# A change to a kernel

A Trainium2 kernel in raw Bass. Each change is traced through the code before it is run; then its result is given, and at the end why.

## The inputs

From the reference program:

~~~python
D_MODEL = 1024
BATCH = 1
SEQ = 512
DEPTH = 2
N_MIXERS = 2
SB_HEADS = 16
SB_HEAD_DIM = D_MODEL // SB_HEADS
Q_BLOCK = 128
D_RNN = (D_MODEL * 5) // 4
LRU_BLOCKS = 10
LRU_BLOCK_W = D_RNN // LRU_BLOCKS
CONV_W = 4
LRU_C = 8.0
D_FF = ((8 * D_MODEL // 3 + 127) // 128) * 128
N_SUB = 3
MACARON_W = 0.5
EPS = 1e-6
N_SB_LAYERS = (DEPTH + 1) // 2
N_LRU_LAYERS = DEPTH // 2
HEAD_DIM = 64
ROPE_THETA = 10000.0
RMS_EPS = 1e-6
N_BRANCH = 3
A_HEADS = 6
A_WIDTH = A_HEADS * HEAD_DIM
A_BLOCK = 256
A_TOPK = 3
A_QCHUNK = 32
B_HEADS = 6
B_WIDTH = B_HEADS * HEAD_DIM
B_KV_DIM = HEAD_DIM
B_TOPK = 256
B_IDX_HEADS = 4
B_IDX_DIM = HEAD_DIM
B_QCHUNK = 128
C_GROUPS = ((128, 1), (512, 4), (2048, 16))
C_SLOTS = 4
C_HEADS = C_SLOTS * len(C_GROUPS)
C_WIDTH = C_SLOTS * HEAD_DIM
C_BLOCK = 128
IN_WIDTH = sum(IN_SPLITS)
IN_OFFSETS = tuple(int(o) for o in np.cumsum(IN_SPLITS)[:-1])
_drawn_inputs = setup_inputs
def setup_inputs(seed=0):
    out = dict(first_inputs(seed))
    for name, value in second_inputs(seed + 1).items():
        if name != "x":
            out[name + "_2"] = value
    return out
def setup_inputs(seed=0):
    import zlib
    import numpy as np
    out = dict(_drawn_inputs(seed))
    spreads = {}
    factors = {'lru_b_r': 5.628, 'norm_g_2': 5.272, 'final_norm_g_2': 2.808}
    for name, (base, spread) in spreads.items():
        noise = np.random.default_rng([zlib.crc32(name.encode()), seed]).standard_normal(out[name].shape)
        drawn = base * np.exp(spread * noise) if base else spread * noise
        out[name] = jnp.asarray(drawn.astype(out[name].dtype))
    for name, factor in factors.items():
        out[name] = (out[name] * factor).astype(out[name].dtype)
    return out
~~~

## The kernel

This version passes the check below. Parts that the changes do not touch are left out, as marked.

~~~python
from contextlib import ExitStack
import numpy as np
import concourse.bass as bass
from concourse import mybir
F32 = mybir.dt.float32
F32R = mybir.dt.float32r
ALU = mybir.AluOpType
ACT = mybir.ActivationFunctionType
AX = mybir.AxisListType
P = 128
MASKED = -1.0e30
NOT_CAUSAL = -3.0e38
PICKED = -3.4e38
PICKED_BELOW = -3.2e38
ENGINES = ("PE", "ACT", "DVE", "POOL")
COMBOS = ((0, 0), (0, 1), (1, 0))
# ... lines 17 to 21 left out
        self.engine, self.steps, self.count, self.passed, self.newest = engine, steps, {}, {}, (None, 0)
    def up(self, sem, *step, by=1):
        n = self.count[id(sem)] = self.count.get(id(sem), 0) + by
        self.newest = (sem, n)
        if step:
            self.steps[step] = (sem, n)
        return sem, by
    def mark(self, *step):
        self.steps[step] = self.newest
    def wait_ge(self, sem, value):
        if value > self.passed.get(id(sem), 0):
            self.passed[id(sem)] = value
            self.engine.wait_ge(sem, value)
def build(nc, t, out):
    S, D = t["x"].shape[1:]
    KD = D // P
    NT = S // P
    FF = t["ffn_w_down"].shape[2]
    RNN = t["lru_w_out"].shape[1]
    NB = RNN // P
    HD = 64
    PANEL = 2 * P
    RAW = KD * PANEL
    SCALE = HD ** -0.5
    EPS = 1e-6
    HT = NT // 2
    TRI = S * (NT + 1) // 2
    ROW_AT = {3: 0, 2: 512, 0: 896, 1: 1024}
    COL_AT = {0: 0, 1: 512, 3: 896, 2: 1024}
    HALF = (slice(0, S // 2), slice(S // 2, S))
    with ExitStack() as ctx:
        def sb(name, shape, dt=F32):
            return ctx.enter_context(nc.sbuf_tensor(name, shape, dt))
# ... lines 55 to 57 left out
        H = (sb("h_high", [P, KD, S], F32R), sb("h_low", [P, KD, S], F32R))
        with nc.sbuf_tensor("y_plain", [P, 2, KD, S], F32) as y_plain:
            pass
        Y = (sb("y_high", [P, KD, S], F32R), sb("y_low", [P, KD, S], F32R))
        NRAW, NW = 4, 3
        raw, w_low = [], []
        for i in range(NRAW):
            with nc.sbuf_tensor(f"raw{i}", [P, RAW], F32) as r:
                raw.append(r)
            w_low.append(sb(f"w_low{i}", [P, RAW], F32R))
# ... lines 68 to 75 stand in the diff
        mod_acc = sb("mod_acc", [P, D])
        inv = sb("inv", [P, S])
# ... lines 78 to 84 stand in the diff
        psum = ctx.enter_context(nc.psum_tensor("psum", [P, 8, 512], F32))
        flat = psum[:, :, :].rearrange("p b c -> p (b c)")
        s_product, s_turn, s_attend, s_sums = (sem(n) for n in ("product_summed", "transposed", "attention_summed", "column_sums"))
        s_high, s_taken, s_square, s_act = (sem(n) for n in ("w_high_cast", "psum_taken", "normed_act", "activated"))
        s_low, s_gemv, s_norm, s_vec = (sem(n) for n in ("w_low_left", "mod_summed", "normed_dve", "vector_done"))
        s_plow, s_const, s_pool = (sem(n) for n in ("w_low_left_pool", "constants_made", "pool_done"))
# ... lines 91 to 93 left out
        steps, base_of = {}, {}
        counting = [True]
        def at(*step):
            return steps.get(step, (None, 0)) if counting[0] else steps[step]
        def fence(q, name):
            for engine in ENGINES:
                q.wait_ge(*at("past", name, engine))
        def tiles(first, *shape):
            n = int(np.prod(shape))
            assert first + n <= AREA, (first, n)
            a = area[:, first:first + n]
            if len(shape) == 2:
                a = a.rearrange("p (a b) -> p a b", a=shape[0])
            return a
# ... lines 108 to 125 left out
            IN[name] = off
            off += n
# ... lines 128 to 135 stand in the diff
        MERGED = ((0, 3), (3, 6), (6, 8))
        IN_HEADS = ((("b_q", 0), 256), (("b_q", 256), 256), (("b_g", 0), 256), (("b_g", 256), 128), (("c_q", 0), 256), (("c_k", 0), 256),
                    (("c_v", 0), 256), (("c_q", 256), 256), (("c_k", 256), 256), (("c_v", 256), 256), (("c_q", 512), 256),
                    (("c_k", 512), 256), (("c_v", 512), 256), (("m_g", 0), 256), (("m_g", D), 256), (("c_g", 0), 256), (("m_g", 2 * D), 256))
        panels, number = [], {}
        def piece(src, k, first=0):
            return first, src.shape[1] * k, k, src.rearrange("(k p) n -> p k n", p=P)
        NC = D // PANEL
        unmixed = set()
        def panel(stage, what, pieces, low="DVE"):
            number[stage, *what] = len(panels)
            panels.append(((stage, *what), pieces, low))
        def first_panels(stage, parts):
            for (what, pieces), low in zip(parts, ("POOL", "DVE")):
                unmixed.add(len(panels))
                panel(stage, what, pieces, low)
        def back_panels(stage, row0, w, nk, last=True):
# ... lines 153 to 156 left out
        def ffn_panels(stage):
            layer, which = FFN[stage]
            w = t["ffn_w_gu"][layer, which]
            for row, nk in ROWS_OF_FF:
                for c0 in range(row, row + nk, 2):
                    parts = [((name, c0), [piece(w[:, part + c0 * P:part + c0 * P + PANEL], KD)]) for part, name in ((0, "gate"), (FF, "up"))]
# ... lines 163 to 165 left out
                    for what, pieces in parts:
                        panel(stage, what, pieces)
                back_panels(stage, row, t["ffn_w_down"][layer, which], nk, row + nk == FF // P)
# ... lines 169 to 183 stand in the diff
            w = t["lru_w_in"][0]
            for n0 in range(0, NB, 2):
                parts = [((name, n0), [piece(w[:, part + n0 * P:part + n0 * P + PANEL], KD)]) for part, name in ((0, "gate"), (RNN, "x"))]
# ... lines 187 to 242 left out
        def w_views(stage, *what):
            i = number[stage, *what]
            n = sum(p[1] for p in panels[i][1])
            return i, (w_high[i % NW], w_low[raw_at[raw_of["w", i]]]), n
        AFTER = {"f0": "sb", "sb": "f1", "f1": "f2", "f2": "lru", "lru": "f3", "f3": "h0", "h0": "h1", "h1": "end2"}
# ... lines 248 to 251 left out
        def first_bank(name, p):
            return pair_of(name, 1 + p)
# ... lines 254 to 273 left out
        stats = [small[:, 80:96], small[:, 60:76]]
        spread_from = [inv, mod_acc]
# ... lines 276 to 284 stand in the diff
        lru_rr, lru_ii, lru_aa, lru_th = (tiles(o + 2 * S * (4 + i), 2, S) for i in range(4))
        lru_pad = tiles(o + 16 * S, 2, S + 3)
# ... lines 287 to 388 left out
        def tensor(q):
# ... lines 390 to 394 left out
            def take_pair():
                b = only[0]
                if b is None:
                    b = 2 * (turn_of[0] % 4)
                    turn_of[0] += 1
                for bank in (b, b + 1):
                    wait_free(bank)
                return b
            def wait_free(bank):
                for step in free[bank]:
                    q.wait_ge(*at(*step))
            def free_pair(b, *done):
                free[b] = free[b + 1] = list(done)
# ... lines 408 to 428 left out
            def take(i):
                turn()
                split_to(ahead_of(i))
            def wait_panel(i):
                q.wait_ge(*at("w_high", i))
                q.wait_ge(*at("w_low", i))
# ... lines 435 to 472 left out
            def h_ready(name):
                return lambda k, h: (("h_high", name, k, h), ("h_low", name, k, h))
            def y_ready(name):
                return lambda k, h: (("y_high", name, k), ("y_low", name, k))
# ... lines 477 to 494 left out
            def first_products(stage):
                for h in range(2):
                    for p, what in enumerate(FIRST[stage]):
# ... lines 498 to 507 left out
                        for at_ in range(2 * KD):
# ... lines 509 to 511 left out
                            for a, b in COMBOS:
# ... lines 513 to 517 left out
                                else:
                                    m = at_ % 2
                                    mm = e.matmul(psum[:, base + m, HALF[h]], wv[a][:, k, m * P:(m + 1) * P], H[b][:, k, HALF[h]], start=first, stop=last)
# ... lines 521 to 524 left out
                                    broadcast(stage, 1)
                        if h:
# ... lines 527 to 533 stand in the diff
                        b = product((stage, "back", row0, c), X, x_ready, ks, PANEL)
                        free_pair(b, ("x_added", stage, row0, 2 * c + 1, 1))
                    return
                q.mark("past", ("norm", to_norm), "PE")
                turn()
                base_of["passage", to_norm] = 0 if to_norm in ("h0", "h1") else turn_of[0] % 4
# ... lines 540 to 546 stand in the diff
                    for c in HALVES:
                        key, bank = (stage, "back", row0, c), back_bank(to_norm, c, h)
                        i, w, total = w_views(*key)
                        split_to(beyond_back(stage, row0, c + 2 * h + 1))
                        wait_free(bank)
                        wv = [x[:, :total].rearrange("p (k n) -> p k n", n=PANEL) for x in w]
# ... lines 553 to 572 left out
            def ffn(stage):
                for row, nk in ROWS_OF_FF:
                    for c0 in range(row, row + nk, 2):
# ... lines 576 to 584 left out
                        free_pair(bu, ("gated", stage, c0 + 1))
                    last = row + nk == FF // P
# ... lines 587 to 653 stand in the diff
                    if n0 == 0:
                        first_products(stage)
# ... lines 656 to 947 left out
        def scalar(q):
# ... lines 949 to 959 left out
            def take(key):
                split_to(ahead_of(number[key]))
            def taken_product(key):
                q.wait_ge(*at("product", *key))
                b = base_of.get(key, 0)
                return psum[:, b:b + 2, :]
# ... lines 966 to 1005 left out
            def first_products(stage):
                i = number[stage, *FIRST[stage][0]]
                if stage == "f0":
                    apply(stage, 0)
                    split_to(i + 1)
                else:
                    apply(stage, 0, 5)
                    spread(stage, 1)
                    split_to(i + 2)
                apply(stage, 1)
                split_to(i + 3)
            def split_high(stage, j, k, src, *after):
                for step in after:
                    q.wait_ge(*at(*step))
                e.copy(Y[0][:, k, :], src).then_inc(*q.up(s_act, "y_high", stage, j))
# ... lines 1021 to 1039 left out
            def ffn(stage):
                n = 0
                for row, nk in ROWS_OF_FF:
                    for c0 in range(row, row + nk, 2):
# ... lines 1044 to 1050 left out
                        for m in range(2):
# ... lines 1052 to 1054 left out
                            e.activation(ffn_silu[n % 4], taken_product(gate)[:, m, :], ACT.Silu).then_inc(*q.up(s_taken, "silu", stage, n))
                            if row and m == 0 and c0 == row:
                                q.wait_ge(*at("product", stage, "back", row - KD, NC - 1))
# ... lines 1058 to 1062 left out
            def decay():
                e0, lam = small[:, 16:16 + NB], v("lru_lambda", 0, NB)
                q.wait_ge(*at("vec"))
                e.activation(e0, lam, ACT.Abs).then_inc(*q.up(s_act))
                q.wait_ge(*q.newest)
# ... lines 1068 to 1119 stand in the diff
                def project_in(n0, between=None):
                    gate, x, s = (stage, "gate", n0), (stage, "x", n0), n0 // 2 % 2
# ... lines 1122 to 1131 left out
                    e.activation(lru_gelu[s], taken_product(gate), ACT.Gelu_apprx_tanh).then_inc(*q.up(s_taken, "gelu", n0))
# ... lines 1133 to 1183 left out
            def hybrid(layer):
# ... lines 1185 to 1343 left out
                for j in range(KD):
                    q.wait_ge(*at("merged", stage, j // 2))
                    e.copy(H[0][:, j, :], L.merged[:, j, :]).then_inc(*q.up(s_act, "merged_high", stage, j))
                project_back(stage, 0, AFTER[stage])
            q.wait_ge(*at("tables_turned"))
# ... lines 1349 to 1354 stand in the diff
                e.copy(xT[:, j, :], psum[:, b + j % 2, :]).then_inc(*q.up(s_act, "x_first", j))
                q.mark("x", "f0", j, 0)
# ... lines 1357 to 1379 left out
        def vector(q):
            e = q.engine
            stream, late = [0], [None]
            def turn():
                if late[0] is None:
                    return
                layer, sub, part = late[0]
                late[0] = None
                b, o = base_of.get(("mod", layer, sub, part), 0), (3 * sub + part) * KD
                q.wait_ge(*at("mod_turned", layer, sub, part))
                q.wait_ge(*at("vec"))
                e.tensor_tensor(mods[layer][:, o:o + KD], psum[:, b, 0:KD], v(f"mod_b{layer}", o, KD), ALU.add).then_inc(
                    *q.up(s_vec, "mod", layer, sub, part))
# ... lines 1393 to 1421 left out
            def take(key):
                turn()
                split_to(ahead_of(number[key]))
            def taken_product(key):
                q.wait_ge(*at("product", *key))
                b = base_of.get(key, 0)
                return psum[:, b:b + 2, :]
# ... lines 1429 to 1515 left out
                    e.scalar_tensor_tensor(scaled_tile(name, j), xT[:, j, hs], gain_of(name, j), spread_inv[name == "h0"], ALU.mult, ALU.mult).then_inc(
                        *q.up(s_norm, "scaled", name, h, j))
# ... lines 1518 to 1547 left out
            def split_low(stage, j, k, src, high=None):
                q.wait_ge(*at("y_high", stage, j))
                e.tensor_tensor(Y[1][:, k, :], src, Y[0][:, k, :].bitcast(F32), ALU.subtract).then_inc(*q.up(s_vec, "y_low", stage, j))
# ... lines 1551 to 1631 left out
            def decay():
# ... lines 1633 to 1644 left out
                e.tensor_scalar(p0, s2, 1.0 / (2 * TERMS - 1), 1.0 / (2 * TERMS - 3), ALU.mult, ALU.add).then_inc(*q.up(s_vec))
                for i in range(TERMS - 3, -1, -1):
# ... lines 1647 to 1649 left out
                    e.tensor_scalar(p0, p0, 1.0 / (2 * i + 1), None, ALU.add).then_inc(*q.up(s_vec))
# ... lines 1651 to 1654 left out
                e.scalar_tensor_tensor(p0, p0, 2.0, s2, ALU.mult, ALU.add).then_inc(*q.up(s_vec))
                q.wait_ge(*q.newest)
# ... lines 1657 to 1688 stand in the diff
                def project_in(n0, between=None):
                    gate, x, xc = (stage, "gate", n0), (stage, "x", n0), lru_xc[n0 // 2 % 2]
# ... lines 1691 to 1739 left out
            def hybrid(layer):
# ... lines 1741 to 1787 left out
                def some(k):
                    for n in rounds[:k]:
                        row, m8 = L.score[:, ROW_AT[n]:ROW_AT[n] + P * (n + 1)], L.best[:, 8 * n:8 * n + 8]
                        q.wait_ge(*at("index_masked", stage))
                        q.wait_ge(*picked.get(n, (None, 0)))
# ... lines 1793 to 1797 left out
                def select():
                    some(len(rounds))
                    for n in range(1, NT):
# ... lines 1801 to 1807 stand in the diff
                rope_rest("a_q", 256)
                take((stage, "a_k", 128))
# ... lines 1810 to 1813 left out
                q.wait_ge(*at("gate_sigmoid", stage, "a_v", 256))
                e.tensor_tensor(L.ag[:, 0, :], L.ag[:, 0, :], taken_product((stage, "a_v", 256))[:, 1, :], ALU.mult).then_inc(
# ... lines 1816 to 1819 left out
                q.mark("past", (stage, "heads_begin"), "DVE")
                beside = {0: lambda: some(6), 1: lambda: some(6), 2: lambda: some(6), 3: lambda: some(6), 5: select}
# ... lines 1822 to 1828 stand in the diff
                def row_max(i):
                    buf, m0, width = L.SS[i % 3], 16 * (i % 3), L.width(i)
                    mask, made = mask_of(i)
                    fence(q, (stage, "heads_begin"))
                    q.wait_ge(*at("scores", stage, i))
# ... lines 1834 to 1838 left out
                    e.scalar_tensor_tensor(buf[:, 0:width], flat[:, 0:width], SCALE, mask[:, 0:width], ALU.mult, ALU.add).then_inc(
# ... lines 1840 to 1842 left out
                    for a, b, n in L.rows(i):
                        e.tensor_reduce(L.stat[:, o:o + n], buf[:, a:b].rearrange("p (n c) -> p n c", n=n), AX.X, ALU.max).then_inc(*q.up(s_vec))
# ... lines 1845 to 1984 left out
        def gpsimd(q):
# ... lines 1986 to 1994 left out
            def take(key):
                split_to(ahead_of(number[key]))
            def first_products(stage):
                split_to(number[stage, *FIRST[stage][0]] + 3)
            def project_back(stage, row0, to_norm=None):
                if not to_norm:
                    for c in range(NC):
                        take((stage, "back", row0, c))
                    return
                q.mark("past", ("norm", to_norm), "POOL")
                split_to(beyond_back(stage, row0, NC + 1))
            def ffn(stage):
                for row, nk in ROWS_OF_FF:
                    for c0 in range(row, row + nk, 2):
# ... lines 2009 to 2011 left out
                        else:
                            first_products(stage)
                            q.mark("past", (stage, "area"), "POOL")
# ... lines 2015 to 2047 stand in the diff
                def second(n0):
                    q.wait_ge(*at("lru_is", n0 + 1))
                    q.wait_ge(*at("conv", n0 + 1))
                    e.tensor_tensor(lru_ii, lru_ii, lru_xc[n0 // 2 % 2], ALU.mult).then_inc(*q.up(s_pool, "lru_ix", n0))
                    q.wait_ge(*at("lru_scan", n0 + 1))
                    q.wait_ge(*at("gelu", n0))
                    e.tensor_tensor(lru_rr, lru_rr, lru_gelu[n0 // 2 % 2], ALU.mult).then_inc(*q.up(s_pool, "lru_gated", n0))
# ... lines 2055 to 2073 left out
            def hybrid(layer):
# ... lines 2075 to 2142 left out
                e.memset(sel, 1.0).then_inc(*q.up(s_pool))
                q.wait_ge(*q.newest)
                e.affine_select(out=sel, in_=sel, pattern=[[P, 2], [1, P]], compare_op=ALU.is_ge, fill=0.0, base=0, channel_multiplier=-HD).then_inc(
                    *q.up(s_pool))
                q.wait_ge(*q.newest)
                e.affine_select(out=sel, in_=sel, pattern=[[-P, 2], [-1, P]], compare_op=ALU.is_gt, fill=0.0, base=HD, channel_multiplier=HD).then_inc(
# ... lines 2149 to 2154 left out
                            take((stage, "m_g", b * D + jj * PANEL))
                    take((stage, "branches", jj))
# ... lines 2157 to 2174 stand in the diff
            ffn("f0")
            stick_breaking()
# ... lines 2177 to 2182 left out
        def sync(q):
# ... lines 2184 to 2203 left out
            def take(key):
                split_to(ahead_of(number[key]))
            def first_products(stage):
                split_to(number[stage, *FIRST[stage][0]] + 1)
            def project_back(stage, row0, last=True):
                if last:
                    split_to(beyond_back(stage, row0, NC + 1))
                    return
                for c in range(NC):
                    take((stage, "back", row0, c))
            def ffn(stage):
                for row, nk in ROWS_OF_FF:
                    for c0 in range(row, row + nk, 2):
# ... lines 2217 to 2219 left out
                        else:
                            first_products(stage)
# ... lines 2222 to 2231 stand in the diff
                for n0 in range(0, NB, 2):
                    if n0:
# ... lines 2234 to 2366 left out
~~~

## The check

Each version is built for the chip and then run in the instruction-level simulator with its race detector on. The run must end, and the outputs must be finite and agree with the reference within bounds. A version can fail by a data race, a semaphore race, a deadlock, NaN or inf, wrong values, a read of memory that it has not written, or a refusal by the build. The simulator fills memory that was never written with NaN and refuses most reads of bytes that still belong to an earlier tile.

## Change 1, to the kernel above

~~~diff
--- before.py
+++ after.py
@@ -68,8 +68,7 @@
         w_high = [sb(f"w_high{i}", [P, RAW], F32R) for i in range(NW)]
         ident = sb("ident", [P, P])
         ones = sb("ones", [P, P])
-        neg_tri = sb("neg_tri", [P, P])
-        neg_ones = sb("neg_ones", [P, P])
+        neg_parts = sb("neg_parts", [P, 2, P], F32R)
         causal = sb("causal", [P, TRI])
         rope_c = sb("rope_c", [P, S])
         rope_s = sb("rope_s", [P, S])
@@ -78,7 +77,10 @@
         vec = sb("vec", [P, 336])
         small = sb("small", [P, 96])
         AREA = 13312
+        with nc.sbuf_tensor("before_parts", [P, 12 * S], F32), nc.sbuf_tensor("sb_parts", [P, 4, TRI], F32R) as sb_parts:
+            pass
         area = sb("area", [P, AREA])
+        neg_tri, neg_ones = area[:, 24 * S:24 * S + P], area[:, 24 * S + P:24 * S + 2 * P]
         mods = [sb(f"mod{i}", [P, 9 * KD]) for i in range(2)]
         gain_in = sb("gain_in", [P, KD])
         gain_out = sb("gain_out", [P, KD])
@@ -128,8 +130,11 @@
         FFN = {"f0": (0, 0), "f1": (0, 1), "f2": (1, 0), "f3": (1, 1)}
         ROWS_OF_FF = [(row, min(KD, FF // P - row)) for row in range(0, FF // P, KD)]
         EARLY = NB - KD
-        SB_ORDER = ((0, 0), (1, 0), (0, 2), (1, 2), (2, 0), (2, 2))
-        FIRST = {"sb": ((0, 0, 0), (1, 0, 0)), "lru": (("gate", 0), ("x", 0)), "h0": (("i_q", 0), ("a_v", 0)), "h1": (("i_q", 0), ("a_v", 0))}
+        UNITS, PAIRS = KD // 2, KD
+        SB_BESIDE = {2 * u: [(2, u)] for u in range(UNITS)}
+        SB_BESIDE.update({2 * u + 1: [(0, u + 1), (1, u + 1)] for u in range(UNITS - 1)})
+        COL_OF = (COL_AT, {2: 0, 0: 256, 1: 768, 3: 1152})
+        FIRST = {"sb": ((0, 0), (1, 0)), "lru": (("gate", 0), ("x", 0)), "h0": (("i_q", 0), ("a_v", 0)), "h1": (("i_q", 0), ("a_v", 0))}
         FIRST.update({stage: (("gate", 0), ("up", 0)) for stage in FFN})
         HALVES = (1, 2, 3)
         BACK_BANK = ((0, 1, 2), (0, 3, 2))
@@ -169,15 +174,13 @@
         def plan():
             ffn_panels("f0")
             w = t["sb_w_qkv"][0]
-            for g in range(2):
-                parts = []
-                for part, c0 in SB_ORDER:
-                    o = part * D + (4 * g + c0) * P
-                    parts.append(((part, g, c0), [piece(w[:, o:o + PANEL], KD)]))
-                if g == 0:
-                    first_panels("sb", parts[0:2])
-                for what, pieces in parts[2 * (1 - g):]:
-                    panel("sb", what, pieces)
+            def unit(part, u):
+                o = part * D + u * PANEL
+                return (part, u), [piece(w[:, o:o + PANEL], KD)]
+            first_panels("sb", [unit(0, 0), unit(1, 0)])
+            for pair in range(PAIRS):
+                for part, u in SB_BESIDE.get(pair, ()):
+                    panel("sb", *unit(part, u))
             back_panels("sb", 0, t["sb_w_o"][0], KD)
             ffn_panels("f1")
             ffn_panels("f2")
@@ -276,9 +279,11 @@
         x_rows, t_rows = tiles(0, NT, D), tiles(NT * D, len(groups), P)
         ffn_silu = [tiles((6 + i) * S, S) for i in range(4)]
         ffn_gated = [tiles((10 + i) * S, S) for i in range(4)]
-        sb_q, sb_k, sb_v = (tiles(4 * S * i, 4, S) for i in range(3))
-        sb_tmp = [tiles(12 * S + TRI * i, TRI) for i in range(3)]
-        sb_sp = [tiles(12 * S + TRI * (3 + i), TRI) for i in range(2)]
+        sb_q, sb_k, sb_v = ([tiles(2 * S * (2 * i + j), 2, S) for j in range(2)] for i in range(3))
+        sb_v = [a.rearrange("p a b -> p (a b)").rearrange("p (t c) -> p t c", t=NT) for a in sb_v]
+        sb_sp = [tiles(12 * S + TRI * x, TRI) for x in range(2)]
+        sb_low, sb_high = ([sb_parts[:, 2 * i + x, :] for x in range(2)] for i in range(2))
+        sb_w = [tiles(12 * S + TRI * 4, TRI), causal[:, :]]
         lru_wr, lru_wi = (tiles(2 * S + RNN * i, NB, P) for i in range(2))
         o = 2 * S + 2 * RNN
         lru_gelu, lru_xc = ([tiles(o + 2 * S * (2 * i + j), 2, S) for j in range(2)] for i in range(2))
@@ -527,7 +532,7 @@
                             mm.then_inc(*q.up(s_product, "product", *key))
                             q.mark("w_done", i)
                 turn_of[0] = 0 if stage in ("h0", "h1") else pair_of(stage, 3) // 2
-            def project_back(stage, X, x_ready, row0, nk, first=0, to_norm=None):
+            def project_back(stage, X, x_ready, row0, nk, first=0, to_norm=None, begun=False):
                 ks = [(first + i) % KD for i in range(nk)]
                 if not to_norm:
                     for c in range(NC):
@@ -540,7 +545,8 @@
                 for c in range(NC):
                     if c not in HALVES:
                         only[0] = pair_of(to_norm, c)
-                        product((stage, "back", row0, c), X, x_ready, ks, PANEL)
+                        if not begun:
+                            product((stage, "back", row0, c), X, x_ready, ks, PANEL)
                         free_pair(only[0], ("x_added", stage, row0, 2 * c + 1, 1))
                 only[0] = None
                 for h in range(2):
@@ -587,67 +593,106 @@
                     project_back(stage, Y, lambda k, h: (("y_high", stage, row + k), ("y_low", stage, row + k)), row, nk,
                                  to_norm=AFTER[stage] if last else None)
             def stick_breaking():
-                stage = "sb"
-                for g in range(2):
-                    q.mark("past", (stage, g), "PE")
-                    if g == 0:
-                        first_products(stage)
-                        q.mark("past", (stage, g), "PE")
-                        for p, what in enumerate(FIRST[stage]):
-                            free_pair(first_bank(stage, p), ("qkv", stage, *what))
-                    for part, c0 in SB_ORDER[2 * (1 - g):]:
-                        key = (stage, part, g, c0)
-                        if part < 2:
-                            b = product(key, H, h_ready(stage), range(KD), PANEL)
-                        else:
-                            b = product_tokens(key, H, h_ready(stage), PANEL)
-                        free_pair(b, ("qkv", *key))
-                    for bank in range(8):
-                        wait_free(bank)
-                    def scores(h):
-                        s, ti, r0 = h % 2, h // 2, (h % 2) * HD
-                        if h > 1:
-                            q.wait_ge(*at("sb_weighed", g, h - 2))
-                        q.wait_ge(*at("qkv", stage, 0, g, ti // 2 * 2))
-                        q.wait_ge(*at("qkv", stage, 1, g, ti // 2 * 2))
-                        for i in range(NT):
-                            o = s * 1536 + COL_AT[i]
-                            m = e.matmul(flat[:, o:o + S - P * i], sb_k[r0:r0 + HD, ti, i * P:(i + 1) * P], sb_q[r0:r0 + HD, ti, i * P:S],
-                                         start=(i != 3), stop=True, skip_group_check=True)
-                        m.then_inc(*q.up(s_attend, "sb_scores", g, h))
-                    def weigh(h):
-                        s = h % 2
-                        q.wait_ge(*at("sb_masked", g, h))
-                        q.wait_ge(*at("sb_keep", g, h))
-                        for i in range(NT):
+                stage, hr = "sb", h_ready("sb")
+                first_products(stage)
+                q.mark("past", (stage, "area"), "PE")
+                for i, what in enumerate(FIRST[stage]):
+                    free_pair(first_bank(stage, i), ("qkv", *what))
+                only[0] = 6
+                def beside(part, u):
+                    key = (stage, part, u)
+                    b = product_tokens(key, H, hr, PANEL) if part == 2 else product(key, H, hr, range(KD), PANEL)
+                    free_pair(b, ("qkv", part, u))
+                def scores(p):
+                    u, ti = p // 2, p % 2
+                    q.wait_ge(*at("qkv", 0, u))
+                    q.wait_ge(*at("qkv", 1, u))
+                    if p:
+                        q.wait_ge(*at("sb_weighed", p - 1, 0))
+                    for x, i in ((0, 0), (1, 0), (0, 2), (1, 1), (0, 1), (1, 3), (0, 3), (1, 2)):
+                        if p and (x, i) == (1, 0):
+                            q.wait_ge(*at("sb_weighed", p - 1, 1))
+                        if (x, i) == (1, 2):
+                            q.wait_ge(*at("sb_scored", p))
+                        r0, o = x * HD, x * TRI + COL_OF[x][i]
+                        m = e.matmul(flat[:, o:o + S - P * i], sb_k[u % 2][r0:r0 + HD, ti, i * P:(i + 1) * P], sb_q[u % 2][r0:r0 + HD, ti, i * P:S],
+                                     start=(i < 2 or (x, i) == (0, 2)), stop=True, skip_group_check=True)
+                        if (x, i) == (0, 2):
+                            m.then_inc(*q.up(s_attend, "sb_scored", p))
+                    m.then_inc(*q.up(s_attend, "sb_scores", p))
+                def weigh(p):
+                    q.wait_ge(*at("neg_parts"))
+                    q.wait_ge(*at("sb_keep", p, 1))
+                    for x in range(2):
+                        parts = (sb_high[x], sb_low[x])
+                        blocks = [(0, i) for i in range(NT)] + [(1, i) for i in range(NT)] if x == 0 else [(0, 2), (1, 2)] + [
+                            (part, i) for part in range(2) for i in (0, 1, 3)]
+                        for part, i in blocks:
+                            q.wait_ge(*at("sb_high" if part == 0 else "sb_low", p, x))
                             for j in range(i, NT):
-                                o = s * 1536 + COL_AT[i] + P * (j - i)
-                                m = e.matmul(flat[:, o:o + S - P * j], neg_tri[:, :] if i == j else neg_ones[:, :],
-                                             sb_sp[s][:, COL_AT[j]:COL_AT[j] + S - P * j], start=False, stop=True, skip_group_check=True)
-                        m.then_inc(*q.up(s_attend, "sb_later", g, h))
-                    def values(h):
-                        ti, r0, ob = h // 2, (h % 2) * HD, 6 + h // 2 % 2
-                        q.wait_ge(*at("sb_zeroed", g, h))
-                        q.wait_ge(*at("qkv", stage, 2, g, ti // 2 * 2))
-                        if ti > 1:
-                            for low in ("y_high", "y_low"):
-                                q.wait_ge(*at(low, stage, 4 * g + ti - 2))
-                        for i in range(NT):
-                            m = e.matmul(psum[r0:r0 + HD, ob, i * P:S], sb_v[:, i, ti * P + r0:ti * P + r0 + HD],
-                                         sb_tmp[h % 3][:, COL_AT[i]:COL_AT[i] + S - P * i], start=(i == 0), stop=(i == NT - 1), skip_group_check=True)
-                        m.then_inc(*q.up(s_attend, "sb_out", g, h))
-                    scores(0)
-                    for h in range(10):
-                        if h >= 2:
-                            values(h - 2)
-                        if h + 1 < 8:
-                            scores(h + 1)
-                        if h < 8:
-                            weigh(h)
-                    for bank in range(8):
-                        free[bank] = [("past", (stage, "heads", g), x) for x in ENGINES]
-                    q.mark("past", (stage, "heads", g), "PE")
-                project_back(stage, Y, y_ready(stage), 0, KD, to_norm=AFTER[stage])
+                                o, c = x * TRI + COL_OF[x][i] + P * (j - i), COL_OF[x][j]
+                                m = e.matmul(flat[:, o:o + S - P * j], neg_parts[:, 0 if i == j else 1, :], parts[part][:, c:c + S - P * j],
+                                             start=False, stop=True, skip_group_check=True)
+                            if x and (part, i) == (1, 2):
+                                m.then_inc(*q.up(s_attend, "sb_shared", p))
+                        m.then_inc(*q.up(s_attend, "sb_later", p, x))
+                def values(p):
+                    u, ti, out_bank = p // 2, p % 2, 5
+                    for x in range(2):
+                        q.wait_ge(*at("sb_zeroed", p, x))
+                    q.wait_ge(*at("qkv", 2, u))
+                    if p:
+                        q.wait_ge(*at("y_high", stage, p - 1))
+                        q.wait_ge(*at("y_low", stage, p - 1))
+                    else:
+                        wait_free(out_bank)
+                    for i in range(NT):
+                        for x in range(2):
+                            c, r0 = COL_OF[x][i], x * HD
+                            m = e.matmul(psum[r0:r0 + HD, out_bank, i * P:S], sb_v[u % 2][:, i, ti * P + r0:ti * P + r0 + HD], sb_w[x][:, c:c + S - P * i],
+                                         start=(i == 0), stop=(i == NT - 1), skip_group_check=True)
+                    m.then_inc(*q.up(s_attend, "sb_out", p))
+                for bank in range(5):
+                    wait_free(bank)
+                scores(0)
+                for p in range(PAIRS):
+                    for part, u in SB_BESIDE.get(p, ()):
+                        beside(part, u)
+                    if p == PAIRS - 1:
+                        begin_back(stage, 0, KD - 2)
+                    if p:
+                        values(p - 1)
+                    weigh(p)
+                    if p + 1 < PAIRS:
+                        scores(p + 1)
+                begin_back(stage, KD - 2, KD - 1)
+                values(PAIRS - 1)
+                begin_back(stage, KD - 1, KD)
+                for bank in range(5):
+                    free[bank] = [("sb_weighed", PAIRS - 1, x) for x in range(2)]
+                free[5] = [("y_low", stage, PAIRS - 1)]
+                only[0] = None
+                turn_of[0] = 3
+                q.mark("past", (stage, "heads"), "PE")
+                project_back(stage, Y, y_ready(stage), 0, KD, to_norm=AFTER[stage], begun=True)
+            def begin_back(stage, k0, k1):
+                key = (stage, "back", 0, 0)
+                i, w, total = w_views(*key)
+                if k0 == 0:
+                    take(i)
+                    base_of[key] = take_pair()
+                wv = [x[:, :total].rearrange("p (k n) -> p k n", n=PANEL) for x in w]
+                wait_panel(i)
+                for k in range(k0, k1):
+                    q.wait_ge(*at("y_high", stage, k))
+                    q.wait_ge(*at("y_low", stage, k))
+                    for m in range(2):
+                        for a, b in COMBOS:
+                            mm = e.matmul(psum[:, base_of[key] + m, :], wv[a][:, k, m * P:(m + 1) * P], Y[b][:, k, :],
+                                          start=(k == 0 and (a, b) == COMBOS[0]), stop=(k == KD - 1 and (a, b) == COMBOS[-1]))
+                if k1 == KD:
+                    mm.then_inc(*q.up(s_product, "product", *key))
+                    q.mark("w_done", i)
             def rglru():
                 stage = "lru"
                 def project_in(n0):
@@ -1068,52 +1113,55 @@
                 e.activation(e0, e0, ACT.Exp, scale=-1.0).then_inc(*q.up(s_act, "decay_exp"))
             def stick_breaking():
                 stage = "sb"
-                for g in range(2):
-                    q.mark("past", (stage, g), "ACT")
-                    if g == 0:
-                        first_products(stage)
-                        q.mark("past", (stage, g), "ACT")
-                    for part, c0 in SB_ORDER:
-                        key = (stage, part, g, c0)
-                        if key in number:
-                            take(key)
-                        if part < 2:
-                            fence(q, (stage, g))
-                            e.mul((sb_q, sb_k)[part][:, c0:c0 + 2, :], taken_product(key), SCALE if part == 0 else 1.0).then_inc(
-                                *q.up(s_taken, "qkv", *key))
-                            continue
-                        q.wait_ge(*at("product", *key))
-                        b = base_of.get(key, 0)
-                        view = flat[:, b * 512:(b + 2) * 512].rearrange("p (t c) -> p t c", c=PANEL)
-                        e.copy(sb_v[:, :, c0 * P:c0 * P + PANEL], view).then_inc(*q.up(s_taken, "qkv", *key))
-                    e.preload_act_table_set("natural_log_exp_and_others")
-                    def scores(h):
-                        tmp, z = sb_tmp[h % 3], flat[:, h % 2 * 1536:h % 2 * 1536 + TRI]
-                        q.wait_ge(*at("sb_scores", g, h))
-                        if h >= 3:
-                            q.wait_ge(*at("sb_out", g, h - 3))
-                        e.activation(tmp, z, ACT.Abs).then_inc(*q.up(s_act))
+                first_products(stage)
+                q.mark("past", (stage, "area"), "ACT")
+                fence(q, (stage, "area"))
+                def kept(part, u):
+                    key = (stage, part, u)
+                    q.wait_ge(*at("product", *key))
+                    if u > 1:
+                        q.wait_ge(*at("sb_out" if part == 2 else "sb_scores", 2 * u - 3))
+                    if part < 2:
+                        e.mul((sb_q, sb_k)[part][u % 2], taken_product(key), SCALE if part == 0 else 1.0).then_inc(*q.up(s_taken, "qkv", part, u))
+                        return
+                    b = base_of.get(key, 0)
+                    e.copy(sb_v[u % 2], flat[:, b * 512:(b + 2) * 512].rearrange("p (t c) -> p t c", c=PANEL)).then_inc(*q.up(s_taken, "qkv", part, u))
+                for what in FIRST[stage]:
+                    kept(*what)
+                e.preload_act_table_set("natural_log_exp_and_others")
+                for p in range(PAIRS):
+                    for x in range(2):
+                        q.wait_ge(*at("sb_scores", p))
+                        if p:
+                            q.wait_ge(*at("sb_later", p - 1, x))
+                        e.activation(sb_sp[x], flat[:, x * TRI:(x + 1) * TRI], ACT.Abs).then_inc(*q.up(s_act, "sb_size", p, x))
+                    for x in range(2):
+                        q.wait_ge(*at("sb_size", p, x))
+                        e.activation(sb_sp[x], sb_sp[x], ACT.Exp, scale=-1.0).then_inc(*q.up(s_act))
                         q.wait_ge(*q.newest)
-                        e.activation(tmp, tmp, ACT.Exp, scale=-1.0).then_inc(*q.up(s_act))
-                        q.wait_ge(*q.newest)
-                        e.activation(tmp, tmp, ACT.Ln, bias=1.0).then_inc(*q.up(s_act, "sb_log", g, h))
-                    def weigh(h):
-                        q.wait_ge(*at("sb_later", g, h))
-                        q.wait_ge(*at("sb_keep", g, h))
-                        e.activation(sb_tmp[h % 3], flat[:, h % 2 * 1536:h % 2 * 1536 + TRI], ACT.Exp).then_inc(*q.up(s_act, "sb_weighed", g, h))
-                    def values(h):
-                        if h % 2:
-                            ti = h // 2
-                            split_high(stage, 4 * g + ti, 4 * g + ti, psum[:, 6 + ti % 2, :], ("sb_out", g, h))
-                    scores(0)
-                    for h in range(10):
-                        if h >= 2:
-                            values(h - 2)
-                        if h + 1 < 8:
-                            scores(h + 1)
-                        if h < 8:
-                            weigh(h)
-                    q.mark("past", (stage, "heads", g), "ACT")
+                        e.activation(sb_sp[x], sb_sp[x], ACT.Ln, bias=1.0).then_inc(*q.up(s_act, "sb_log", p, x))
+                    for x in range(2):
+                        q.wait_ge(*at("sb_masked", p, x))
+                        if p:
+                            q.wait_ge(*at("sb_later", p - 1, x))
+                        e.copy(sb_high[x], sb_sp[x]).then_inc(*q.up(s_act, "sb_high", p, x))
+                    for part, u in SB_BESIDE.get(p, ()):
+                        take((stage, part, u))
+                        kept(part, u)
+                    if p == PAIRS - 1:
+                        take((stage, "back", 0, 0))
+                    if p:
+                        split_high(stage, p - 1, p - 1, psum[:, 5, :], ("sb_out", p - 1))
+                    for x in range(2):
+                        q.wait_ge(*at("sb_later", p, x))
+                        q.wait_ge(*at("sb_shared", p))
+                        if p:
+                            q.wait_ge(*at("sb_out", p - 1))
+                        else:
+                            q.wait_ge(*at("past", "consts", "POOL"))
+                        e.activation(sb_w[x], flat[:, x * TRI:(x + 1) * TRI], ACT.Exp).then_inc(*q.up(s_act, "sb_weighed", p, x))
+                split_high(stage, PAIRS - 1, PAIRS - 1, psum[:, 5, :], ("sb_out", PAIRS - 1))
+                q.mark("past", (stage, "heads"), "ACT")
                 project_back(stage, 0, AFTER[stage])
             def rglru():
                 stage = "lru"
@@ -1349,6 +1397,9 @@
             e.copy(vec[:, 0:n_vec], psum[:, 0, 0:n_vec]).then_inc(*q.up(s_act, "vec"))
             q.wait_ge(*q.newest)
             e.activation(v("c_act", 0, KD), v("c", 0, KD), ACT.Silu).then_inc(*q.up(s_act, "c_act"))
+            q.wait_ge(*at("past", "consts", "POOL"))
+            for i, a in enumerate((neg_tri, neg_ones)):
+                e.copy(neg_parts[:, i, :], a).then_inc(*q.up(s_act, "neg_parts"))
             for j in range(KD):
                 q.wait_ge(*at("x_turned", j))
                 b = base_of.get(("x_turned", j // 2 * 2), 0)
@@ -1657,32 +1708,29 @@
                 e.tensor_scalar(dec, p0, -8.0, None, ALU.mult).then_inc(*q.up(s_vec, "decay"))
             def stick_breaking():
                 stage = "sb"
-                for g in range(2):
-                    q.mark("past", (stage, g), "DVE")
-                    if g == 0:
-                        first_products(stage)
-                        q.mark("past", (stage, g), "DVE")
-                    for part, c0 in SB_ORDER:
-                        if (stage, part, g, c0) in number:
-                            take((stage, part, g, c0))
-                    def scores(h):
-                        q.wait_ge(*at("sb_log", g, h))
-                        if h >= 2:
-                            q.wait_ge(*at("sb_later", g, h - 2))
-                        e.scalar_tensor_tensor(sb_sp[h % 2], flat[:, h % 2 * 1536:h % 2 * 1536 + TRI], 0.0, sb_tmp[h % 3], ALU.max, ALU.add).then_inc(
-                            *q.up(s_vec, "sb_keep", g, h))
-                    def values(h):
-                        if h % 2:
-                            ti = h // 2
-                            split_low(stage, 4 * g + ti, 4 * g + ti, psum[:, 6 + ti % 2, :])
-                    scores(0)
-                    for h in range(10):
-                        if h >= 2:
-                            values(h - 2)
-                        if h + 1 < 8:
-                            scores(h + 1)
-                    q.mark("past", (stage, "heads", g), "DVE")
+                first_products(stage)
+                q.mark("past", (stage, "area"), "DVE")
+                fence(q, (stage, "area"))
+                for p in range(PAIRS):
+                    turn()
+                    for x in range(2):
+                        z = flat[:, x * TRI:(x + 1) * TRI]
+                        q.wait_ge(*at("sb_log", p, x))
+                        q.wait_ge(*at("sb_size", p, 1))
+                        e.scalar_tensor_tensor(sb_sp[x], z, 0.0, sb_sp[x], ALU.max, ALU.add).then_inc(*q.up(s_vec, "sb_keep", p, x))
+                    for x in range(2):
+                        q.wait_ge(*at("sb_masked", p, x))
+                        q.wait_ge(*at("sb_high", p, x))
+                        e.tensor_tensor(sb_low[x], sb_sp[x], sb_high[x].bitcast(F32), ALU.subtract).then_inc(*q.up(s_vec, "sb_low", p, x))
+                    for part, u in SB_BESIDE.get(p, ()):
+                        take((stage, part, u))
+                    if p == PAIRS - 1:
+                        take((stage, "back", 0, 0))
+                    if p:
+                        split_low(stage, p - 1, p - 1, psum[:, 5, :])
                 out_gain(stage)
+                split_low(stage, PAIRS - 1, PAIRS - 1, psum[:, 5, :])
+                q.mark("past", (stage, "heads"), "DVE")
                 project_back(stage, 0, x_of(stage), AFTER[stage])
             def rglru():
                 stage = "lru"
@@ -1801,7 +1849,7 @@
                         row = L.score[:, ROW_AT[n]:ROW_AT[n] + P * (n + 1)]
                         q.wait_ge(*picked[n])
                         e.tensor_scalar(row, row, PICKED_BELOW, MASKED, ALU.is_ge, ALU.mult).then_inc(*q.up(s_vec))
-                    q.wait_ge(*at("past", "consts", "POOL"))
+                    q.wait_ge(*at("causal_made"))
                     e.tensor_copy(L.score[:, ROW_AT[0]:ROW_AT[0] + P], causal[:, ROW_AT[0]:ROW_AT[0] + P]).then_inc(*q.up(s_vec, "selected", stage))
                 take((stage, "a_q", 256))
                 some(4)
@@ -1822,7 +1870,7 @@
                 def mask_of(i):
                     kind, h, g = L.heads[i]
                     if kind == "A":
-                        return causal[:, :], ("past", "consts", "POOL")
+                        return causal[:, :], ("causal_made",)
                     if kind == "B":
                         return L.score, ("selected", stage)
                     return L.masks[g], ("mask", stage, g)
@@ -2015,33 +2063,30 @@
                     project_back(stage, row, AFTER[stage] if row + nk == FF // P else None)
             def stick_breaking():
                 stage = "sb"
-                def upper(buf, i):
-                    blk = buf[:, COL_AT[i]:COL_AT[i] + P]
+                def upper(buf, x, i):
+                    blk = buf[:, COL_OF[x][i]:COL_OF[x][i] + P]
                     return e.affine_select(out=blk, in_=blk, pattern=[[1, P]], compare_op=ALU.is_gt, fill=0.0, base=0, channel_multiplier=-1)
-                for g in range(2):
-                    q.mark("past", (stage, g), "POOL")
-                    if g == 0:
-                        first_products(stage)
-                        q.mark("past", (stage, g), "POOL")
-                    for part, c0 in SB_ORDER:
-                        if (stage, part, g, c0) in number:
-                            take((stage, part, g, c0))
-                    def scores(h):
-                        q.wait_ge(*at("sb_keep", g, h))
+                first_products(stage)
+                q.mark("past", (stage, "area"), "POOL")
+                for p in range(PAIRS):
+                    for x in range(2):
+                        q.wait_ge(*at("sb_keep", p, x))
                         for i in range(NT):
-                            m = upper(sb_sp[h % 2], i)
-                        m.then_inc(*q.up(s_pool, "sb_masked", g, h))
-                    def weigh(h):
-                        q.wait_ge(*at("sb_weighed", g, h))
+                            m = upper(sb_sp[x], x, i)
+                        m.then_inc(*q.up(s_pool, "sb_masked", p, x))
+                    for x in range(2):
+                        q.wait_ge(*at("sb_weighed", p, x))
                         for i in range(NT):
-                            m = upper(sb_tmp[h % 3], i)
-                        m.then_inc(*q.up(s_pool, "sb_zeroed", g, h))
-                    scores(0)
-                    for h in range(8):
-                        if h + 1 < 8:
-                            scores(h + 1)
-                        weigh(h)
-                    q.mark("past", (stage, "heads", g), "POOL")
+                            m = upper(sb_w[x], x, i)
+                        m.then_inc(*q.up(s_pool, "sb_zeroed", p, x))
+                q.mark("past", (stage, "heads"), "POOL")
+                q.wait_ge(*at("sb_out", PAIRS - 1))
+                e.memset(causal[:, :], 0.0).then_inc(*q.up(s_pool))
+                q.wait_ge(*q.newest)
+                for n in range(NT):
+                    blk = causal[:, ROW_AT[n] + n * P:ROW_AT[n] + (n + 1) * P]
+                    m = e.affine_select(out=blk, in_=blk, pattern=[[-1, P]], compare_op=ALU.is_ge, fill=MASKED, base=0, channel_multiplier=1)
+                m.then_inc(*q.up(s_pool, "causal_made"))
                 project_back(stage, 0, AFTER[stage])
             def rglru():
                 stage = "lru"
@@ -2157,18 +2202,13 @@
                 q.mark("past", (stage, "merged"), "POOL")
                 project_back(stage, 0, AFTER[stage])
             e.memset(ones[:, :], 1.0).then_inc(*q.up(s_const))
-            e.memset(neg_ones[:, :], -1.0).then_inc(*q.up(s_const))
+            e.memset(neg_ones, -1.0).then_inc(*q.up(s_const))
             e.memset(small[:, 0:1], EPS).then_inc(*q.up(s_const))
-            e.memset(causal[:, :], 0.0).then_inc(*q.up(s_const))
             q.wait_ge(*q.newest)
             e.affine_select(out=ident[:, :], in_=ones[:, :], pattern=[[1, P]], compare_op=ALU.is_equal, fill=0.0, base=0, channel_multiplier=-1).then_inc(
                 *q.up(s_const))
-            e.affine_select(out=neg_tri[:, :], in_=neg_ones[:, :], pattern=[[-1, P]], compare_op=ALU.is_ge, fill=0.0, base=0, channel_multiplier=1).then_inc(
+            e.affine_select(out=neg_tri, in_=neg_ones, pattern=[[-1, P]], compare_op=ALU.is_ge, fill=0.0, base=0, channel_multiplier=1).then_inc(
                 *q.up(s_const))
-            for n in range(NT):
-                blk = causal[:, ROW_AT[n] + n * P:ROW_AT[n] + (n + 1) * P]
-                e.affine_select(out=blk, in_=blk, pattern=[[-1, P]], compare_op=ALU.is_ge, fill=MASKED, base=0, channel_multiplier=1).then_inc(
-                    *q.up(s_const))
             q.mark("past", "consts", "POOL")
             q.mark("past", ("norm", "f0"), "POOL")
             split_to(0)
@@ -2222,10 +2262,9 @@
                     project_back(stage, row, row + nk == FF // P)
             def stick_breaking():
                 first_products("sb")
-                for g in range(2):
-                    for part, c0 in SB_ORDER:
-                        if ("sb", part, g, c0) in number:
-                            take(("sb", part, g, c0))
+                for p in range(PAIRS):
+                    for part, u in SB_BESIDE.get(p, ()):
+                        take(("sb", part, u))
                 project_back("sb", 0)
             def rglru():
                 stage = "lru"
~~~

### Trace

1. The hunks in order.
- Allocation: `neg_tri`/`neg_ones` become `neg_parts` [P,2,128] F32R. `sb_parts` [P,4,1280] F32R is aliased under `area`. The F32 sources move to area 12288..12544.
- Constants and plan: `SB_ORDER` becomes `SB_BESIDE`, `COL_OF`, and keys (part, u). Panels run as units beside head pairs.
- Tiles: double-buffered `sb_q/k/v`; `sb_sp`, `sb_low`, `sb_high`; `sb_w[1]` is `causal`.
- PE: `begun` in `project_back`, new `stick_breaking`, `begin_back`; banks 0-4 scores, 5 values, 6-7 products.
- ACT: new loop; `neg_parts` copies.
- DVE: new loop; `causal_made` waits in the hybrid.
- POOL: new loop; `causal` rebuilt at the end; constants trimmed.
- SP: takes follow `SB_BESIDE`.

2. Space and aliases. S=512, TRI=1280. Two [P,128] F32 tensors leave and one [P,2,128] enters, so there is no growth. `before_parts` is 6144 words and `sb_parts` 5120, ending at 11264 of 13312. `sb_sp[x]` = `tiles(12*S+TRI*x)` is 6144..8704, and `sb_low[x]` = `sb_parts[:, x]` covers exactly the same words. `sb_high` is 8704..11264 and `sb_w[0]` 11264..12544. The low write is therefore in place, and `sb_w[0]` lies over the constant sources.

3. Is a source constant lost before use? POOL makes `neg_ones`, waits, then makes `neg_tri`; the mark "consts" follows. ACT waits for it, then runs `e.copy(neg_parts[:, i, :], a)` near the start. PE waits `at("neg_parts")`, the second copy's count. The first `sb_w[0]` write is a later ACT instruction on a strict FIFO queue, behind waits that depend on those copies. `x_rows` ends at 4096 and `ffn_gated` at 14*512=7168; neither reaches 12288. Closed for the printed tiles.

4. Layout of pair scores. x=0: i=0 at 0..512 (bank 0), i=1 at 512..896 and i=3 at 896..1024 (bank 1), i=2 at 1024..1280 (bank 2). x=1 from 1280: i=2 at 1280..1536 (bank 2), i=0 at 1536..2048 (bank 3), i=1 at 2048..2432 and i=3 to 2560 (bank 4). No block crosses a bank. Starts are (0,0), (1,0), (0,2), (1,1), (0,1). The later (1,3), (0,3), (1,2) find their bits clear, so they overwrite. The Trainium skill's PSUM page describes this idiom, with disjoint columns.

5. Bank 2 gets x=0 from rows 0-63 and x=1 from rows 64-127. Can those row tiles collide? The PSUM page says different row tiles must not write one bank at once. `q.wait_ge(*at("sb_scored", p))` before (1,2) waits on the increment carried by (0,2) itself. Banks 1 and 4 each hold a single x. Closed. In `values`, partitions 0-63 and 64-127 of bank 5 are column tiles with K=128, and each x starts its own quadrants.

6. Bank 2 across engines. Both Abs reads are on ACT. DVE's keep waits `at("sb_size", p, 1)`, so both have finished. PE `weigh` waits `sb_keep(p, 1)`, the last DVE read. For x=1, PE does (0,2) and (1,2) first, then increments `sb_shared`; ACT's Exp for x=0 waits `sb_later(p,0)` and `sb_shared(p)`. PE then writes only banks 3 and 4. Next, `scores(p+1)` writes bank 0 after `sb_weighed(p,0)` and everything else after `sb_weighed(p,1)`. Closed.

7. In-place SBUF chain at p=0: Abs, Exp, Ln (each waited), DVE keep, POOL `upper`, ACT `sb_high` after `sb_masked`, DVE low after `sb_masked` and `sb_high`. PE reads high and low after their own steps. At p=1, Abs and the high copy wait `sb_later(0,x)`, so PE has left both copies. `sb_w` is rewritten after `sb_out(p-1)`; PE reads it after `sb_zeroed(p,x)` for both x. Keep has one PSUM input, which is legal. PE's operands in `weigh` are both F32R, written as F32R by ACT or DVE.

8. Arithmetic. `neg_tri` keeps -1 where k' >= k. Output columns COL[i]+128(j-i) have width S-128j, matching the source at COL[j]. High plus low restores softplus times exact -1. Pair p has u=p//2, ti=p%2, so chunk 2u+ti=p goes to Y column p. `sb_v` becomes [P,4,256], indexed ti*128+r0. Values agree.

9. Double buffers. `kept(0,2)` runs at p=3 into `sb_q[0]`, last read by `scores(1)`; the wait is `sb_scores(2*2-3)`. `kept(2,2)` at p=4 waits `sb_out(1)`, issued at PE's p=2. `scores(4)` at the end of p=3 waits `qkv(0,2)`, issued by ACT before its weighing of p=3. Closed.

10. Deadlock? At p=1 PE does beside (0,1) and (1,1) in banks 6-7; the second waits `qkv(0,1)`. ACT reaches that after `sb_high(1)`, which needs POOL, DVE and `scores(1)` only. `values(0)` needs `sb_zeroed(0)` and `qkv(2,0)`, both from p=0. ACT's `split_high(0)` precedes its Exp of p=1, and PE's `values(0)` precedes `weigh(1)`. POOL's masked(p) follows zeroed(p-1), which ACT has already fed. At p=7, `begin_back(0,6)` needs Y columns 0-5, completed at p=6; column 6 needs `sb_out(6)`, issued before `weigh(7)`; `values(7)` waits `y_low(6)`. The last `begin_back` waits column 7. No printed cycle.

11. ACT's `take((stage,"back",0,0))` comes before PE frees that panel. Were `ahead_of` to demand a slot released by `w_done` of the same panel, there would be a cycle. Its lines are left out; for NW=3 a look-ahead stopping at i+2 would need only panel i-1, finished at p=6. DVE's `turn()` at each pair is met by a PE take in the same pair: every p from 0 to 6 has an entry, and 7 has `begin_back`.

12. `turn_of[0] = 3` then `project_back`, whose `turn()` runs while banks 6-7 hold the back product. If a mod transpose were due there, it might take pair 6, whose `free` entry does not yet name `x_added`. Lines 408-428 are left out. With no turn due, the passage starts at 3, consistent with bank 6. The risk remains and is not shown.

13. `causal`. POOL waits `sb_out(7)`, refills, waits, then selects with the same pattern; `causal_made` is on the last one. Both printed hybrid readers now wait for it. POOL's FIFO completion is used as in `upper`. The last-pair banks are freed by `sb_weighed(7,x)` and `y_low(7)`.

14. No fault is established. The riskiest new access is the shared bank 2, closed by `sb_scored`, `sb_size(p,1)` and `sb_shared`. The residue is the unseen mod turn and look-ahead around `begin_back`. The forecast is a pass.

Verdict before the run: it passes the check (chance of passing: 73 in 100).

### Result

The version passed the check. It also gave the right result on a Trainium2 chip.

## Why change 1 passed

A near version was refused by the build:

~~~text
AssertionError: ran out of SBUF while allocating tensor mod0 (dt.float32[128, 72]); need 288B, have 160B (base=229184, top=229344)
  line 2393, in kernel: build(nc, aps, out)
  line 83, in build: mods = [sb(f"mod{i}", [P, 9 * KD]) for i in range(2)]
  line 54, in sb: return ctx.enter_context(nc.sbuf_tensor(name, shape, dt))
~~~

From that version to this one (the hunks that bear on the fault; 6 others are left out):

~~~diff
--- before.py
+++ after.py
@@ -69,6 +69,4 @@
         ident = sb("ident", [P, P])
         ones = sb("ones", [P, P])
-        neg_tri = sb("neg_tri", [P, P])
-        neg_ones = sb("neg_ones", [P, P])
         neg_parts = sb("neg_parts", [P, 2, P], F32R)
         causal = sb("causal", [P, TRI])
@@ -80,5 +78,8 @@
         small = sb("small", [P, 96])
         AREA = 13312
+        with nc.sbuf_tensor("before_parts", [P, 12 * S], F32), nc.sbuf_tensor("sb_parts", [P, 4, TRI], F32R) as sb_parts:
+            pass
         area = sb("area", [P, AREA])
+        neg_tri, neg_ones = area[:, 24 * S:24 * S + P], area[:, 24 * S + P:24 * S + 2 * P]
         mods = [sb(f"mod{i}", [P, 9 * KD]) for i in range(2)]
         gain_in = sb("gain_in", [P, KD])
@@ -1386,5 +1400,5 @@
             q.wait_ge(*at("past", "consts", "POOL"))
             for i, a in enumerate((neg_tri, neg_ones)):
-                e.copy(neg_parts[:, i, :], a[:, :]).then_inc(*q.up(s_act, "neg_parts"))
+                e.copy(neg_parts[:, i, :], a).then_inc(*q.up(s_act, "neg_parts"))
             for j in range(KD):
                 q.wait_ge(*at("x_turned", j))
@@ -2193,10 +2203,10 @@
                 project_back(stage, 0, AFTER[stage])
             e.memset(ones[:, :], 1.0).then_inc(*q.up(s_const))
-            e.memset(neg_ones[:, :], -1.0).then_inc(*q.up(s_const))
+            e.memset(neg_ones, -1.0).then_inc(*q.up(s_const))
             e.memset(small[:, 0:1], EPS).then_inc(*q.up(s_const))
             q.wait_ge(*q.newest)
             e.affine_select(out=ident[:, :], in_=ones[:, :], pattern=[[1, P]], compare_op=ALU.is_equal, fill=0.0, base=0, channel_multiplier=-1).then_inc(
                 *q.up(s_const))
-            e.affine_select(out=neg_tri[:, :], in_=neg_ones[:, :], pattern=[[-1, P]], compare_op=ALU.is_ge, fill=0.0, base=0, channel_multiplier=1).then_inc(
+            e.affine_select(out=neg_tri, in_=neg_ones, pattern=[[-1, P]], compare_op=ALU.is_ge, fill=0.0, base=0, channel_multiplier=1).then_inc(
                 *q.up(s_const))
             q.mark("past", "consts", "POOL")
~~~

The change most easily breaks on SBUF space. The near version kept `neg_tri` and `neg_ones` as allocations beside the new `neg_parts`. Each source is 128 F32 words, 512 bytes per partition, so the pair costs 1024 bytes. The build message reports 160 bytes left where `mod0` needs 288.

The version that passes drops those two allocations and defines `neg_tri, neg_ones = area[:, 24 * S:24 * S + P], area[:, 24 * S + P:24 * S + 2 * P]`. By declared sizes that leaves 1184 bytes at `mod0`. The two `mods`, `gain_in` and `gain_out` need 576 + 64 = 640. Against the original kernel, 1024 bytes leave and 1024 enter. The deciding rule, that named tensors must fit below the top, comes from the message.

The saving creates a lifetime duty: words 12288 to 12544 lie inside `sb_w[0]`, words 11264 to 12544. ACT copies the sources with `e.copy(neg_parts[:, i, :], a)` after `q.wait_ge(*at("past", "consts", "POOL"))`, early in its program. The write of `sb_w[0]` comes later on the same queue, which the Trainium skill's PSUM page calls strict FIFO, and behind `sb_later`, whose matmuls waited for `neg_parts`. The sources are dead by then.

The trace in hindsight. Step 2 decided the space question by finding no growth, and step 3 closed the reuse of the source words; the near run bears out that this space was critical. Step 10 is false in "needs POOL, DVE and `scores(1)` only": before the high copy ACT also runs `q.wait_ge(*at("sb_later", p - 1, x))`, so it needs both `sb_later(0, x)` too. PE issues those in `weigh(0)`, before `scores(1)`, so the conclusion stands. Step 14 ranked bank 2 as the riskiest access, while the near run was refused for space. Steps 11 and 12 rested on left-out lines; the pass shows that neither doubt fails in the checked run. The bank 2 reasoning in steps 5 and 6 recounts correctly, but the near build stopped before testing it: not run.

To carry over. When a change adds a converted copy of constants in nearly full SBUF, add up the bytes with the originals still allocated. If the originals move into a scratch area, check that the copies finish before the first later write over those words.
